# A change to a kernel

A Trainium2 kernel in raw Bass. Each change is traced through the code before it is run; then its result is given, and at the end why.

## The inputs

From the reference program:

~~~python
D_MODEL = 1024
BATCH = 1
SEQ = 512
DEPTH = 2
HEAD_DIM = 64
NSA_HEADS = 8
NSA_KV_GROUPS = 1
NSA_HPG = NSA_HEADS // NSA_KV_GROUPS
SB_HEADS = 4
SB_HEAD_DIM = 128
ROPE_THETA = 500000.0
ROT_DIM = HEAD_DIM // 4
CMP_BLOCK = 32
CMP_STRIDE = 16
CMP_HIDDEN = 256
SEL_BLOCK = 64
SEL_TOP_N = 8
WINDOW = 512
Q_BLOCK = 128
D_FF = 4 * D_MODEL
RMS_EPS = 1e-6
NSA_W = NSA_HEADS * HEAD_DIM
KV_W = NSA_KV_GROUPS * HEAD_DIM
SB_W = SB_HEADS * SB_HEAD_DIM
IN_W = NSA_W + 6 * KV_W + 3 * NSA_HEADS + 3 * SB_W + 2 * D_MODEL
GRID_W = 64
CTX_LEN = 256
N_MIXERS = 2
D_FF_2 = 4 * D_MODEL
N_MOD = 6
NORM_EPS = 1e-6
MLA_HEADS = 8
MLA_NOPE = 128
MLA_ROPE = 64
MLA_V = 128
MLA_Q_RANK = 384
MLA_KV_RANK = 256
ROPE_BASE = 10000.0
GLA_HEADS = 4
GLA_DK = D_MODEL // 2 // GLA_HEADS
GLA_DV = D_MODEL // GLA_HEADS
GLA_GATE_RANK = 16
GLA_TAU = 16.0
GLA_CHUNK = 64
_drawn_inputs = setup_inputs
def setup_inputs(seed=0):
    out = dict(first_inputs(seed))
    for name, value in second_inputs(seed + 1).items():
        if name != "x":
            out[name + "_2"] = value
    return out
def setup_inputs(seed=0):
    import zlib
    import numpy as np
    out = dict(_drawn_inputs(seed))
    spreads = {}
    factors = {'ctx_2': 2.671,
     'norm_g_2': 5.792,
     'mla_g_q_2': 8.0,
     'mla_g_kv_2': 8.0,
     'gla_b_gate_2': 6.349,
     'gla_g_o_2': 8.0}
    for name, (base, spread) in spreads.items():
        noise = np.random.default_rng([zlib.crc32(name.encode()), seed]).standard_normal(out[name].shape)
        drawn = base * np.exp(spread * noise) if base else spread * noise
        out[name] = jnp.asarray(drawn.astype(out[name].dtype))
    for name, factor in factors.items():
        out[name] = (out[name] * factor).astype(out[name].dtype)
    return out
~~~

## The kernel

This version passes the check below. Parts that the changes do not touch are left out, as marked.

~~~python
from contextlib import ExitStack, contextmanager
import numpy as np
import concourse.bass as bass
from concourse import mybir
F32 = mybir.dt.float32
F32R = mybir.dt.float32r
I32 = mybir.dt.int32
U32 = mybir.dt.uint32
ALU = mybir.AluOpType
ACT = mybir.ActivationFunctionType
AX_X = mybir.AxisListType.X
P = 128
D = 1024
KT = D // P
# ... lines 15 to 18 left out
UNIT = 2048
# ... lines 20 to 27 left out
QT = SEQ // P
UNITS_QKV = 10
# ... lines 30 to 32 left out
FF_GROUPS = 8
UNITS_FF = 4 * FF_GROUPS
# ... lines 35 to 37 left out
ADA_W = U_ADA * 256 // FF_GROUPS
# ... lines 39 to 93 left out
def load_unit(sp, k, n, src, width=UNIT, it=0, per=0):
    if n >= 2:
        sp.wait_ge(k.w_hi, n - 1 + per * it)
        sp.wait_ge(k.w_lo, n - 1 + per * it)
    sp.dma_start(k.raw[:, n % 2, 0:width], src).then_inc(k.w_loaded[n % 2], 16)
def split_hi(act, k, n, used=None, width=UNIT, it=0, per=0):
    act.wait_ge(k.w_loaded[n % 2], 16 * (n // 2 + 1) + 8 * per * it)
    if used is not None:
        act.wait_ge(*used)
    act.activation(k.whi[:, slot(k, n), 0:width], k.raw[:, n % 2, 0:width], ACT.Copy).then_inc(k.w_hi, 1)
def split_lo(dve, k, n, width=UNIT, it=0, per=0):
    dve.wait_ge(k.w_hi, n + 1 + per * it)
    dve.tensor_tensor(k.wlo[:, slot(k, n), 0:width], k.raw[:, n % 2, 0:width],
                      k.whi[:, slot(k, n), 0:width].bitcast(F32), ALU.subtract).then_inc(k.w_lo, 1)
def unit_ready(pe, k, n, it=0, per=0):
    pe.wait_ge(k.w_lo, n + 1 + per * it)
def mm3(pe, outs, whi, wlo, xs, start, stop):
    for c, (out, (xhi, xlo)) in enumerate(zip(outs, xs)):
        pe.matmul(out, whi, xhi, start=start, stop=False)
        pe.matmul(out, whi, xlo, start=False, stop=False)
    for out, (xhi, xlo) in zip(outs, xs):
        last = pe.matmul(out, wlo, xhi, start=False, stop=stop)
    return last
# ... lines 117 to 121 left out
def dense_tile(pe, k, outs, w_tiles, x_hi, x_lo, tok, x_wait=None, rows=None):
    for i in rows or range(len(w_tiles)):
        whi, wlo = w_tiles[i]
        if x_wait is not None:
            x_wait(i)
        xs = [(x_hi[:, i, c0:c0 + w], x_lo[:, i, c0:c0 + w]) for c0, w in chunks(tok)]
        last = mm3(pe, outs, whi, wlo, xs, i == 0, i == len(w_tiles) - 1)
# ... lines 129 to 138 left out
class Norm:
    NAMES = ("squared", "summed", "root", "column", "inverse", "spread", "gathered")
    def __init__(self, k, name, src, kt, tok, bank, it=0, sems=None, adds=None):
        self.k, self.src, self.kt, self.tok, self.bank, self.it = k, src, kt, tok, bank, it
# ... lines 143 to 167 left out
    def act_all(self, act, before=None):
        for t in range(self.kt):
            if before is not None:
# ... lines 171 to 209 left out
    def act_context_first(self, act, before=None):
        for t in range(self.kt):
            self.act_square_cols(act, t, t, SEQ, CTX)
        for t in range(self.kt):
            if before is not None:
# ... lines 215 to 235 left out
    def pe_all(self, pe, before=5):
# ... lines 237 to 263 left out
    def dve_inverse(self, dve, roots=None):
        dve.wait_ge(self.column, 1 + self.it)
        dve.reciprocal(self.nst[:, 0:self.nt], self.stat if roots is None else roots[:, 0:self.nt]).then_inc(self.inverse, 1)
class Normed:
# ... lines 268 to 270 left out
    def dve(self, dve):
# ... lines 272 to 274 left out
        def lo(t):
            dve.wait_ge(self.hi_done, np_ * (t + 1))
            for c0, w, scale, shift in self.parts:
# ... lines 278 to 280 left out
                if shift is None:
# ... lines 282 to 295 left out
    def act(self, act):
        k, n = self.k, self.norm
        np_ = len(self.parts)
        for t in range(n.kt):
            act.wait_ge(self.scaled, np_ * (t + 1))
            for c0, w, scale, shift in self.parts:
                act.activation(self.hi[:, t, c0:c0 + w], k.sqt[:, t % 2, c0:c0 + w], ACT.Identity,
                               bias=0.0 if shift is None else shift[:, t:t + 1]).then_inc(self.hi_done, 1)
# ... lines 304 to 326 left out
class Seam:
# ... lines 328 to 415 left out
    def act_h_hi(self, act, p, t):
        shift = self.parts[p][2]
        act.wait_ge(self.s["h_scaled"], KT * p + t + 1)
        act.activation(self.k.hhi[:, t, self.cols(p)], self.buffer(t, self.cols(p)), ACT.Identity,
                       bias=0.0 if shift is None else shift[:, t:t + 1]).then_inc(self.s["h_hi"], 1)
# ... lines 421 to 442 left out
            self.add(pool, p, t, "odd")
    def dve_h_scale(self, dve, p, t):
        c = self.cols(p)
        if t == 0:
            dve.wait_ge(self.s["x_rows"], p + 1)
        if t >= self.RING:
            dve.wait_ge(self.s["h_lo"], KT * p + t - self.RING + 1)
        dve.scalar_tensor_tensor(self.buffer(t, c), self.k.x[:, t, c], self.parts[p][1][:, t:t + 1], self.rows_bank(p),
                                 ALU.mult, ALU.mult).then_inc(self.s["h_scaled"], 1)
    def dve_h_lo(self, dve, p, t):
        c, shift = self.cols(p), self.parts[p][2]
        dve.wait_ge(self.s["h_hi"], KT * p + t + 1)
        src, hi, lo = self.buffer(t, c), self.k.hhi[:, t, c].bitcast(F32), self.k.hlo[:, t, c]
        if shift is None:
            dve.tensor_tensor(lo, src, hi, ALU.subtract).then_inc(self.s["h_lo"], 1)
        else:
            dve.scalar_tensor_tensor(lo, src, shift[:, t:t + 1], hi, ALU.add, ALU.subtract).then_inc(self.s["h_lo"], 1)
class ProjectHead:
    def __init__(self, k, name, stream, n0, xhi, xlo, y, tok, last_unit, parts, early, split=0, pause=8, finished=()):
        self.k, self.stream, self.n0, self.xhi, self.xlo, self.y, self.tok = k, stream, n0, xhi, xlo, y, tok
        self.last_unit, self.early, self.split, self.pause = last_unit, early, split, pause
        self.seam = Seam(k, name, y, tok, parts)
        self.n = self.seam.n
        self.ready, self.taken = k.sem(f"{name}_ready"), k.sem(f"{name}_taken")
        self.tiles, self.finished = 4 + 4 * self.n, finished
        k.turned_from = n0 + 4
    def slot(self, p, jj):
# ... lines 470 to 476 stand in the diff
        k, n0, seam = self.k, self.n0, self.seam
        keep_busy(pe, k, self.pause)
        for j in range(4):
            if j % 2 == 0:
                unit_ready(pe, k, n0 + j // 2)
            _, outs = tile_out(k, j, self.tok)
            last = dense_tile(pe, k, outs, unit_tiles(k, n0 + j // 2, 0, KT, 256, j % 2), self.xhi, self.xlo, self.tok)
            last.then_inc(self.ready, 1)
        for p in range(self.n):
            c = seam.cols(p)
            for jj in range(4):
                n = n0 + 2 + jj // 2
                if p == 0 and jj % 2 == 0:
                    unit_ready(pe, k, n)
                pe.wait_ge(self.taken, 4 * p + jj + 1)
                w = unit_tiles(k, n, 0, KT, 256, jj % 2)
                for i in range(KT):
                    if p:
                        seam.pe_step(pe, p - 1, KT * jj + i)
                    last = mm3(pe, [self.slot(p, jj)], *w[i], [(self.xhi[:, i, c], self.xlo[:, i, c])], i == 0, i == KT - 1)
                last.then_inc(self.ready, 1)
        stride = 512 * len(chunks(self.tok))
        for p in range(self.n):
            c = seam.cols(p)
            for u in range(2):
                n = n0 + 4 + u
                if p == 0:
                    unit_ready(pe, k, n)
# ... lines 505 to 510 stand in the diff
                            seam.pe_step(pe, self.n - 1, 2 * KT * u + 2 * i + odd)
# ... lines 512 to 522 stand in the diff
        hi, lo = self.early if u == 0 else (k.whi[:, slot(k, self.n0 + 5), :], k.wlo[:, slot(k, self.n0 + 5), :])
        return hi[:, a:a + P], lo[:, a:a + P]
    def act(self, act):
        k, n0, seam = self.k, self.n0, self.seam
        def take(p, j):
            count = j + 1 + (4 * p if j >= 4 else 0)
            if j < 4:
                base, _ = tile_out(k, j, self.tok)
                src, dst = k.ps[:, base:base + self.tok], self.y[:, j, 0:self.tok]
            else:
                src, dst = self.slot(p, j - 4), self.y[:, j, seam.cols(p)]
            act.wait_ge(self.ready, count)
            act.activation(dst, src, ACT.Copy).then_inc(self.taken, 1)
            act.wait_ge(self.taken, count)
            seam.act_y_square(act, p, j)
        for u in range(self.split, 2):
            split_hi(act, k, n0 + u)
        act.activation(k.tiny, k.c["ones"][:, 0:1], ACT.Sqrt)
        for j in range(4):
            take(0, j)
            if j % 2:
                split_hi(act, k, n0 + j // 2 + 2, (self.ready, j + 1))
        for j in range(4, KT):
            take(0, j)
            if j == 5:
                n = n0 + 4
                act.wait_ge(k.w_loaded[n % 2], 16 * (n // 2 + 1))
                act.activation(self.early[0], k.raw[:, n % 2, :], ACT.Copy).then_inc(k.w_hi, 1)
        seam.act_y_root(act, 0)
        for p in range(self.n):
            more = p + 1 < self.n
            if more:
                take(p + 1, 4)
            for t in range(KT):
                seam.act_x_square(act, p, t)
                if more and t == 3:
                    take(p + 1, 5)
# ... lines 560 to 565 stand in the diff
                seam.act_h_hi(act, p, t)
                if more and t == 5:
                    seam.act_y_root(act, p + 1)
    def dve(self, dve):
        k, n0, seam = self.k, self.n0, self.seam
        for u in range(self.split, 2):
            split_lo(dve, k, n0 + u)
        for j in range(4):
            seam.dve_gather(dve, 0, j)
            if j % 2:
                split_lo(dve, k, n0 + j // 2 + 2)
        for j in range(4, KT):
            seam.dve_gather(dve, 0, j)
            if j == 5:
                n = n0 + 4
                dve.wait_ge(k.w_hi, n + 1)
                dve.tensor_tensor(self.early[1], k.raw[:, n % 2, :], self.early[0].bitcast(F32),
                                  ALU.subtract).then_inc(k.w_lo, 1)
        seam.dve_y_inverse(dve, 0)
        for p in range(self.n):
            more = p + 1 < self.n
            for t in range(KT):
                seam.dve_scale(dve, p, t)
                if t % 2:
                    seam.dve_add(dve, p, t - 1)
                if more and t == 3:
                    seam.dve_gather(dve, p + 1, 4)
            if more:
                seam.dve_gather(dve, p + 1, 5)
                if p == self.n - 2:
                    dve.wait_ge(self.ready, self.tiles - 2)
                    split_first(dve, k, n0 + 5, 1)
                seam.dve_gather(dve, p + 1, 6)
            seam.dve_x_inverse(dve, p)
            for t in range(KT):
                seam.dve_h_scale(dve, p, t)
                if t:
                    seam.dve_h_lo(dve, p, t - 1)
                if more and t == 3:
                    seam.dve_gather(dve, p + 1, 7)
                if more and t == 6:
                    seam.dve_y_inverse(dve, p + 1)
            seam.dve_h_lo(dve, p, KT - 1)
# ... lines 609 to 614 stand in the diff
        dve.tensor_copy(k.whi[:, slot(k, m), 0:width], k.raw[:, m % 2, 0:width]).then_inc(k.w_hi, 1)
    for m in range(n, n + count):
        split_lo(dve, k, m, width)
def first_tiles(pe, k, n, cols, count, tok, x_wait, ready):
    outs = [tile_out(k, j, tok)[1] for j in range(count)]
    w = [unit_tiles(k, n, 0, KT, cols, j) for j in range(count)]
    keep_busy(pe, k, 3 * (tok // 256) - 1)
    for i in range(KT):
        x_wait(i)
        xs = [(k.hhi[:, i, c0:c0 + cw], k.hlo[:, i, c0:c0 + cw]) for c0, cw in chunks(tok)]
        for j in range(count):
            last = mm3(pe, outs[j], *w[j][i], xs, i == 0, i == KT - 1)
            if i == KT - 1:
                last.then_inc(ready, 1)
def stage_qkv(nc, k, b, stream, first_unit, norm):
    normed = Normed(k, "h1", norm, k.hhi, k.hlo, [(0, SEQ, b.g[:, 0, :], None)])
    ready, taken = k.sem("qkv_ready"), k.sem("qkv_taken")
    ring, tiles = 4, 2 * UNITS_QKV - 4 + 2 * QT
    n0 = first_unit
    g_taken = k.sem("g_taken")
    turned, half1, half2, rotated = k.sem("rope_turned"), k.sem("rope_cos"), k.sem("rope_sin"), k.sem("rope_done")
    gated, flipped = k.sem("gate_sigmoid"), k.sem("value_flipped")
    b.cw_loaded, b.small_loaded = [k.sem(f"cmp_w_loaded{u}") for u in range(4)], k.sem("cmp_small_loaded")
    srcs = [b.q[:, i, :] for i in range(4)] + [b.kk[:, i, :] for i in range(2)]
    dsts = [b.qr[:, i, :] for i in range(4)] + [b.kr[:, i, :] for i in range(2)]
    stored = [1, 2, 3, 4, 6, 7]
    ROPE_TILE, V_TILE, GATE_TILE = 7, 13, 14
# ... lines 642 to 644 left out
    with nc.Block() as block:
        @block.sync
        def _(sp):
# ... lines 648 to 656 left out
            for u in range(2):
                sp.wait_ge(k.w_lo, n0 + UNITS_QKV - 1 + u)
                sp.dma_start(b.cw[u], b.cw_src[u]).then_inc(b.cw_loaded[u], 16)
            sp.wait_ge(ready, tiles - QT)
# ... lines 661 to 663 left out
        def _(pe):
# ... lines 665 to 684 left out
            for u in range(1, UNITS_QKV):
                n = n0 + u
                unit_ready(pe, k, n)
                if u < UNITS_QKV - 2:
                    for m in range(2):
# ... lines 690 to 693 left out
                        last = dense_tile(pe, k, outs, unit_tiles(k, n, 0, KT, 256, m), k.hhi, k.hlo, SEQ)
                        last.then_inc(ready, 1)
                        j += 1
                else:
                    for t in range(QT):
                        pe.wait_ge(taken, j - ring + 1)
                        out = k.ps[:, (j % ring) * 512:(j % ring) * 512 + 256]
                        for i in range(KT):
                            w = (k.whi[:, n % 2, i * 256:(i + 1) * 256], k.wlo[:, n % 2, i * 256:(i + 1) * 256])
                            last = mm3(pe, [out], k.hhi[:, i, t * P:(t + 1) * P], k.hlo[:, i, t * P:(t + 1) * P],
# ... lines 704 to 707 left out
        def _(dve):
# ... lines 709 to 719 left out
            for u in range(2, 5):
                split_lo(dve, k, n0 + u)
            rotate(0)
            split_lo(dve, k, n0 + 5)
            rotate(1)
            rotate(2)
            split_lo(dve, k, n0 + 6)
            rotate(3)
            rotate(4)
            split_lo(dve, k, n0 + 7)
            rotate(5)
            split_lo(dve, k, n0 + 8)
# ... lines 732 to 741 left out
            split_lo(dve, k, n0 + 9)
# ... lines 743 to 751 left out
        def _(act):
# ... lines 753 to 772 left out
            for u in range(UNITS_QKV):
# ... lines 774 to 791 left out
                if u + 2 < UNITS_QKV:
                    split_hi(act, k, n0 + u + 2, (ready, j))
    assert tiles == 24
# ... lines 795 to 1079 left out
def stage_stick_breaking(nc, k, b, stream, n0):
# ... lines 1081 to 1085 left out
    with nc.Block() as block:
# ... lines 1087 to 1091 left out
        def _(pool):
            pool.memset(b.tot, 0.0).then_inc(s["zeroed"], 1)
            pool.wait_ge(s["zeroed"], 1)
            with pool.Fori(0, SBH) as it:
# ... lines 1096 to 1111 left out
        def head(pe, it, last_head):
# ... lines 1113 to 1132 left out
        def gate_rows(pe, m, rows):
            unit_ready(pe, k, n0)
            tiles = [(b.early_hi[:, i * 256 + m * P:i * 256 + m * P + P], b.early_lo[:, i * 256 + m * P:i * 256 + m * P + P])
                     for i in range(KT)]
            dense_tile(pe, k, [k.ps[:, 2560 + 512 * m:3072 + 512 * m]], tiles, k.hhi, k.hlo, SEQ, rows=rows)
        @block.tensor
        def _(pe):
# ... lines 1140 to 1143 left out
            for it in range(SBH):
                head(pe, it, it == SBH - 1)
        @block.vector
        def _(dve):
            for it in range(SBH):
# ... lines 1149 to 1154 left out
                if it == 0:
# ... lines 1156 to 1158 left out
                    dve.tensor_tensor(b.early_lo, k.raw[:, n0 % 2, :], b.early_hi.bitcast(F32),
                                      ALU.subtract).then_inc(k.w_lo, 1)
# ... lines 1161 to 1189 left out
        def _(act):
            stage_keys(act, 0)
            with act.Fori(0, SBH - 1) as it:
                head_a(act, it, False)
            head_a(act, SBH - 1, True)
def stage_merge(nc, k, b, stream, n0):
# ... lines 1196 to 1199 left out
    with nc.Block() as block:
# ... lines 1201 to 1205 left out
        def _(pe):
            keep_busy(pe, k, 13)
            for it in range(TURNS):
                for pr in range(PAIRS):
                    for u in range(0 if it or pr else 1, 3):
                        n = n0 + 3 * pr + u
                        unit_ready(pe, k, n, it, per)
                        for g in range(2 if u == 2 else 1):
                            for m in range(2):
# ... lines 1215 to 1225 left out
                                if u < 2:
                                    w, xh, xl = unit_tiles(k, n, 0, KT, 256, m), k.hhi, k.hlo
# ... lines 1228 to 1236 left out
        def _(act):
            split_hi(act, k, n0 + 1)
            def turn(it, last_turn):
                for pr in range(PAIRS):
                    base = PAIRS * it + pr
                    for u in range(3):
# ... lines 1243 to 1258 left out
                        if not (last_turn and 3 * pr + u + 2 > per):
                            n = n0 + 3 * pr + u + 2 + per * it
                            split_hi(act, k, n, (s["ready"], 8 * base + (2, 4, 8)[u] - 2) if n > n0 + 2 else None)
# ... lines 1262 to 1264 left out
        def _(dve):
            split_lo(dve, k, n0 + 1)
            def turn(it, last_turn):
                for pr in range(PAIRS):
                    base = PAIRS * it + pr
                    for u in range(3):
# ... lines 1271 to 1290 left out
                            dve.wait_ge(s["lo_done"], 2 * base + 2)
                            dve.sem_inc(s["taken_v"], 2)
                        if not (last_turn and 3 * pr + u + 2 > per):
                            split_lo(dve, k, n0 + 3 * pr + u + 2 + per * it)
            for it in range(TURNS):
                turn(it, it == TURNS - 1)
    return n0 + UNITS_MERGE
def stage_mlp(nc, k, name, stream, n0, y, hid_hi, hid_lo, tok, post, pre, last_unit, y_norm, head=None,
              ada=None):
    names = ("ready", "relu", "squared", "hid_hi", "hid_lo", "added")
    s = {n: k.sem(f"{name}_{n}") for n in names}
    if ada:
        loaded = [k.sem(f"{name}_ada_loaded{i}") for i in range(KT)]
        names = ("latent", "scaled", "context", "summed", "out")
        m = {n: k.sem(f"{name}_ada_{n}") for n in names}
    if head is None:
        n_post = Norm(k, f"{name}_p", y, KT, tok, 1)
        res = Residual(k, f"{name}_r", n_post, k.x, post)
        n_pre = Norm(k, f"{name}_q", k.x, KT, tok, 5)
        normed = Normed(k, f"{name}_h", n_pre, k.hhi, k.hlo, pre)
    ring = 4
    T1, T2 = 4, KT
    last_u = n0 + UNITS_FF
    squares = (k.acc, k.diag)
    with nc.Block() as block:
        @block.sync
        def _(sp):
            def load_rows(it, j):
# ... lines 1319 to 1325 stand in the diff
                for j in range(KT):
                    if j == KT // 2:
                        sp.wait_ge(s["ready"], 2)
                    load_rows(0, j)
            with sp.Fori(0, FF_GROUPS - 1) as it:
                for u in range(4, 6):
                    load_unit(sp, k, n0 + u, stream(n0 + u + 4 * it), it=it, per=4)
                if ada:
                    for j in range(KT):
                        sp.wait_ge(m["latent"], KT * it + j + 1)
                        sp.wait_ge(m["scaled"], KT * it + j + 1)
                        load_rows(it + 1, j)
                for u in range(6, 8):
                    load_unit(sp, k, n0 + u, stream(n0 + u + 4 * it), it=it, per=4)
            for n in range(last_u, min(last_u + 2, last_unit)):
                load_unit(sp, k, n, stream(n))
        @block.gpsimd
        def _(pool):
            if head is None:
                res.pool(pool)
            else:
                head.pool(pool)
            if ada:
                with pool.Fori(0, FF_GROUPS) as it:
                    for j in range(1, KT):
                        pool.wait_ge(m["scaled"], KT * it + j + 1)
                        if j >= 2:
                            pool.wait_ge(m["context"], (KT - 1) * it + j - 1)
                        pool.tensor_tensor(ada.context, ada.context, ada.scaled[:, j % 2, :], ALU.add).then_inc(m["context"], 1)
        @block.tensor
        def _(pe):
            if head is None:
# ... lines 1358 to 1360 left out
                first_tiles(pe, k, n0, 256, 2, tok, lambda i: normed.pe_wait(pe, i), s["ready"])
            else:
                head.pe(pe, s["ready"])
            def sum_rows(it, quarter):
# ... lines 1365 to 1368 left out
                for c, v in [(c, v) for c in range(ADA_C) for v in range(2)][3 * quarter:3 * quarter + 3]:
                    part = (ada.latent, ada.context)[v]
# ... lines 1371 to 1374 left out
            def group(it, first, last_group=False):
                for j in range((2 if head is None else T1) if first else 0, T1 + T2):
                    u = j // 2 if j < T1 else 2 + (j - T1) // 4
                    n = n0 + u
                    if j in (0, 2, 4, 8):
                        unit_ready(pe, k, n, it, 4)
                    if j < T1:
                        if not first:
                            pe.wait_ge(s["added"], T2 * it - (T1 - 1 - j))
                    elif j < 2 * T1:
                        pe.wait_ge(s["relu"], T1 * it + (j - T1) + 1)
                    else:
                        pe.wait_ge(s["added"], T2 * it + j - 2 * T1 + 1)
                    _, outs = tile_out(k, j % ring, tok)
                    if j < T1:
                        last = dense_tile(pe, k, outs, unit_tiles(k, n, 0, KT, 256, j % 2), k.hhi, k.hlo, tok)
                    elif j == T1:
                        dense_tile(pe, k, outs, unit_tiles(k, n, 0, 4, 512, 0), hid_hi, hid_lo, tok,
                                   lambda i: pe.wait_ge(s["hid_lo"], T1 * it + i + 1), range(3))
                        first_outs = outs
                        continue
                    elif j == T1 + 1:
                        dense_tile(pe, k, outs, unit_tiles(k, n, 0, 4, 512, 1), hid_hi, hid_lo, tok, None, range(3))
                        pe.wait_ge(s["hid_lo"], T1 * it + T1)
                        dense_tile(pe, k, first_outs, unit_tiles(k, n, 0, 4, 512, 0), hid_hi, hid_lo, tok, None,
                                   range(3, 4)).then_inc(s["ready"], 1)
                        last = dense_tile(pe, k, outs, unit_tiles(k, n, 0, 4, 512, 1), hid_hi, hid_lo, tok, None, range(3, 4))
                    elif ada and j == T1 + T2 - 1:
                        for i in range(4):
                            sum_rows(it, i)
                            last = dense_tile(pe, k, outs, unit_tiles(k, n, 0, 4, 512, 3), hid_hi, hid_lo, tok, None,
                                              range(i, i + 1))
                    else:
                        last = dense_tile(pe, k, outs, unit_tiles(k, n, 0, 4, 512, (j - T1) % 4), hid_hi, hid_lo, tok)
                    last.then_inc(s["ready"], 1)
                if last_group:
                    if ada:
                        pe.wait_ge(m["out"], FF_GROUPS)
                    y_norm.pe_sum(pe)
            group(0, True)
            with pe.Fori(1, FF_GROUPS - 1) as it:
                group(it, False)
            group(FF_GROUPS - 1, False, True)
        @block.scalar
        def _(act):
            if head is None:
                n_post.act_all(act)
                n_pre.act_all(act, res.wait)
                normed.act(act)
            else:
                head.act(act)
                act.wait_ge(s["ready"], 2)
            def scale_rows(it, j):
                act.wait_ge(loaded[j], 16 * (it + 1))
                if j >= 3:
# ... lines 1430 to 1436 stand in the diff
                for j in range(T1):
                    act.wait_ge(s["ready"], (T1 + T2) * it + j + 1)
                    base, _ = tile_out(k, j % ring, tok)
                    if j >= 2:
# ... lines 1441 to 1452 stand in the diff
                if not last_group:
                    split_hi(act, k, n0 + 5, (s["ready"], (T1 + T2) * it + 12), it=it, per=4)
                if ada and not last_group:
                    take_rows(it)
            def take_rows(it):
# ... lines 1458 to 1464 stand in the diff
            for t in range(KT):
                if ada and t == KT - 1:
                    take_rows(FF_GROUPS - 1)
                act.wait_ge(s["added"], T2 * (FF_GROUPS - 1) + t + 1)
                y_norm.act_square_behind(act, t)
        @block.vector
        def _(dve):
            if head is None:
                n_post.dve_all(dve)
                res.dve(dve)
                split_first(dve, k, n0 + 1, 1)
                n_pre.dve_all(dve)
                normed.dve(dve)
            else:
                head.dve(dve)
            def latent_rows(it, j):
                dve.wait_ge(loaded[j], 16 * (it + 1))
                if j:
                    dve.wait_ge(m["latent"], KT * it + j)
                    dve.scalar_tensor_tensor(ada.latent, ada.raw[j], k.cv[:, j, 0:1], ada.latent, ALU.mult,
                                             ALU.add).then_inc(m["latent"], 1)
                else:
                    dve.wait_ge(m["summed"], it)
                    dve.tensor_scalar(ada.latent, ada.raw[0], k.cv[:, 0, 0:1], None, ALU.mult).then_inc(m["latent"], 1)
            def group(it, first, last_group):
                for j in range(T1):
                    dve.wait_ge(s["relu"], T1 * it + j + 1)
                    relu, sq = k.sqt[:, j % 2, 0:tok], squares[j % 2][:, 0:tok]
                    dve.tensor_tensor(sq, relu, relu, ALU.mult).then_inc(s["squared"], 1)
                    dve.wait_ge(s["squared"], T1 * it + j + 1)
# ... lines 1495 to 1503 stand in the diff
                    base, _ = tile_out(k, (T1 + j) % ring, tok)
                    src = k.ps[:, base:base + tok]
                    if first:
                        dve.tensor_copy(y[:, j, 0:tok], src).then_inc(s["added"], 1)
                    else:
                        dve.tensor_tensor(y[:, j, 0:tok], src, y[:, j, 0:tok], ALU.add).then_inc(s["added"], 1)
                    if ada and j < KT - T1:
                        latent_rows(it, T1 + j)
                    if j % 4 == 3 and not last_group:
                        split_lo(dve, k, n0 + 4 + j // 4, it=it, per=4)
                    if last_group and j:
                        y_norm.dve_gather(dve, j - 1)
                if last_group:
                    y_norm.dve_gather(dve, T2 - 1)
            group(0, True, False)
            with dve.Fori(1, FF_GROUPS - 1) as it:
                group(it, False, False)
            group(FF_GROUPS - 1, False, True)
    k.turned_from = NEVER
    return last_u
def stage_residual(nc, k, name, y, tok, post, norm, next_norm=None, next_unit=None, prefetch=None, reset=None, units=(), store=None):
    res = Residual(k, f"{name}_r", norm, k.x, post)
    with nc.Block() as block:
        if prefetch is not None:
            @block.sync
            def _(sp):
                prefetch(sp)
        if store is not None:
# ... lines 1532 to 1539 left out
        def _(pe):
            norm.pe_spread_columns(pe)
            if next_unit is not None:
                next_norm.pe_context_first(pe)
            elif next_norm is not None:
                next_norm.pe_all(pe)
        @block.scalar
        def _(act):
            if reset is not None:
                act.wait_ge(reset, 1)
            norm.act_root_columns(act)
            if next_unit is not None:
                next_norm.act_context_first(act, res.wait)
            elif next_norm is not None:
                next_norm.act_all(act, res.wait)
        @block.vector
        def _(dve):
            if reset is not None:
# ... lines 1558 to 1560 left out
            if next_unit is not None:
# ... lines 1562 to 1566 left out
            if next_norm is not None:
# ... lines 1568 to 1651 left out
def parts_of(b, layer, norm, tok, shift=None):
    out = []
    for v, (c0, w) in enumerate(((0, SEQ), (SEQ, CTX))):
        if c0 < tok:
            part = (c0, w, b.sc[:, 4 * layer + norm, :, v])
            out.append(part if shift is None else part + (b.mod[:, 6 * layer + shift, :, v],))
    return out
def stage_norm_dense(nc, k, name, stream, n0, n_units, width, cols, out, tok, parts, norm, split=0, after=2, before=None, beyond=0):
    normed = Normed(k, f"{name}_h", norm, k.hhi, k.hlo, parts)
    ready, taken = k.sem(f"{name}_ready"), k.sem(f"{name}_taken")
    ring, per = 4, cols // P
    with nc.Block() as block:
# ... lines 1664 to 1670 left out
        def _(pe):
            unit_ready(pe, k, n0)
            first_tiles(pe, k, n0, cols, per, tok, lambda i: normed.pe_wait(pe, i), ready)
            for j in range(per, n_units * per):
# ... lines 1675 to 1679 left out
                last = dense_tile(pe, k, outs, unit_tiles(k, n0 + j // per, 0, KT, cols, j % per), k.hhi, k.hlo, tok)
                last.then_inc(ready, 1)
        @block.vector
        def _(dve):
            if before is not None:
# ... lines 1685 to 1688 left out
            for u in range(2, n_units + beyond):
                split_lo(dve, k, n0 + u, width)
        @block.scalar
        def _(act):
            normed.act(act)
            for j in range(n_units * per):
# ... lines 1695 to 1697 left out
                if j % per == per - 1 and j // per + 2 < n_units + beyond:
                    split_hi(act, k, n0 + j // per + 2, (ready, j + 1), width)
# ... lines 1700 to 1703 left out
def mla_weights_lo(dve, k, b, n):
    dve.wait_ge(k.w_hi, n + 1)
    dve.tensor_tensor(b.mwlo, b.mraw, b.mwhi.bitcast(F32), ALU.subtract).then_inc(k.w_lo, 1)
def stage_values(nc, k, b, down, stream, n0):
    halves, added, rounded = k.sem("kr_halves"), k.sem("kr_added"), k.sem("kr_hi")
    ready, hi_done, taken = k.sem("values_ready"), k.sem("values_hi"), k.sem("values_taken")
# ... lines 1710 to 1718 left out
    with nc.Block() as block:
        @block.sync
        def _(sp):
            sp.wait_ge(k.w_lo, n0)
# ... lines 1723 to 1728 left out
        def _(pe):
            def values(first, last):
                for j in range(first, last):
# ... lines 1732 to 1735 left out
                    for i in range(2):
# ... lines 1737 to 1740 left out
                        mm = mm3(pe, [psum_tile(j)], b.raw_hi[:, i, c], b.raw_lo[:, i, c], [w], i == 0, i == 1)
# ... lines 1742 to 1762 left out
        def _(act):
            def values(first, last):
                for j in range(first, last):
                    t, g = outs[j]
                    act.wait_ge(ready, j + 1)
                    act.activation(heads_of(k.hhi, t, g), psum_tile(j).rearrange("p (h d) -> p h d", d=P), ACT.Copy,
# ... lines 1769 to 1793 left out
        def _(dve):
            def values(first, last):
                for j in range(first, last):
                    t, g = outs[j]
                    dve.wait_ge(hi_done, j + 1)
                    dve.scalar_tensor_tensor(heads_of(k.hlo, t, g), psum_tile(j).rearrange("p (h d) -> p h d", d=P),
                                             kv.nst[:, t:t + 1], heads_of(k.hhi, t, g).bitcast(F32), ALU.mult,
# ... lines 1801 to 1826 left out
def stage_latent_attention(nc, k, b, stream, n0):
# ... lines 1828 to 1878 left out
    with nc.Block() as block:
        @block.sync
        def _(sp):
            for h in range(1, MH):
                sp.wait_ge(k.w_lo, n0 + h)
# ... lines 1884 to 1890 left out
        def _(pe):
            def project(h, what):
                item = (h, what)
                if what == PROJECT[0]:
                    pe.wait_ge(k.w_lo, n0 + h + 1)
# ... lines 1896 to 1924 left out
            def values(h, pair):
# ... lines 1926 to 1932 left out
                for j in range(n):
                    t = k0 // P + j
                    vhi, vlo = k.hhi[:, h, t * P:(t + 1) * P], k.hlo[:, h, t * P:(t + 1) * P]
# ... lines 1936 to 1957 left out
        def _(dve):
# ... lines 1959 to 1993 left out
            def out_low(h):
                dve.wait_ge(s["hi_done"], h + 1)
                dve.tensor_tensor(k.hlo[:, h, :], k.ps[:, VALUES:VALUES + TOK], k.hhi[:, h, :].bitcast(F32),
# ... lines 1997 to 2031 left out
        def _(act):
# ... lines 2033 to 2061 left out
            def out_high(h):
                act.wait_ge(s["summed"], 3 * h + 3)
                act.activation(k.hhi[:, h, :], k.ps[:, VALUES:VALUES + TOK], ACT.Copy).then_inc(s["hi_done"], 1)
# ... lines 2065 to 2088 left out
def stage_gla(nc, k, b, a, stream, n0, normed):
# ... lines 2090 to 2116 left out
    with nc.Block() as block:
        @block.sync
        def _(sp):
# ... lines 2120 to 2122 left out
            with sp.Fori(0, LAST) as it:
# ... lines 2124 to 2130 left out
        def gate_products(pe, head):
            pe.wait_ge(s["small"], 32 * (head + 1))
# ... lines 2133 to 2137 left out
        def turn_p(pe, it, last_turn):
# ... lines 2139 to 2144 left out
            for t in range(6):
                if t % 2 == 0:
                    pe.wait_ge(s["added"], KT * it + 5 + t // 2)
                for i in range(KT):
                    w = (k.whi[:, V % 2, i * 256:(i + 1) * 256], k.wlo[:, V % 2, i * 256:(i + 1) * 256])
                    last = mm3(pe, [k.ps[:, V_AT[t]:V_AT[t] + 256]], k.hhi[:, i, t * P:(t + 1) * P],
                               k.hlo[:, i, t * P:(t + 1) * P], [w], i == 0, i == KT - 1)
                if t % 2:
                    last.then_inc(s["projected"], 1)
            def gate_tile(m, rows=None):
                return dense_tile(pe, k, [k.ps[:, R_AT[m]:R_AT[m] + 512]], unit_tiles(k, R, 0, KT, 256, m),
                                  k.hhi, k.hlo, SEQ, rows=rows)
# ... lines 2157 to 2219 left out
            else:
                unit_ready(pe, k, NEXT, it, 4)
                keys = lambda rows: dense_tile(pe, k, K_OUT, unit_tiles(k, NEXT, 1024, KT, P, 0), k.hhi, k.hlo, TOK, rows=rows)
                dense_tile(pe, k, Q_OUT, unit_tiles(k, NEXT, 0, KT, P, 0), k.hhi, k.hlo, SEQ).then_inc(s["projected"], 1)
# ... lines 2224 to 2247 left out
        def _(pe):
# ... lines 2249 to 2252 left out
            for i in range(KT):
                normed.pe_wait(pe, i)
                by_row = lambda outs, tiles, tok: dense_tile(pe, k, outs, tiles, k.hhi, k.hlo, tok, rows=[i])
# ... lines 2256 to 2263 left out
            with pe.Fori(0, LAST) as it:
# ... lines 2265 to 2267 left out
        def _(pool):
# ... lines 2269 to 2272 left out
            with pool.Fori(0, GH) as it:
# ... lines 2274 to 2277 left out
        def gate_bias(dve, head):
            for d in range(2):
                dve.wait_ge(s["gated"], 2 * head + d + 1)
                dve.tensor_scalar(g[d], k.ps[:, 2048 + 1024 * d:2048 + 1024 * d + TOK], b.bias[:, d:d + 1], None,
                                  ALU.add).then_inc(s["biased"], 1)
        def turn_v(dve, it, last_turn):
# ... lines 2284 to 2292 left out
            for d in range(2):
# ... lines 2294 to 2297 left out
                if d == 0:
                    dve.tensor_tensor(chunked(tail[0]), total.to_broadcast([P, NCH, CH]), chunked(cum[0]),
                                      ALU.subtract).then_inc(s["ends"], 1)
                    split_lo(dve, k, R, it=it, per=4)
# ... lines 2302 to 2311 left out
            split_lo(dve, k, NEXT, it=it, per=4)
            for d, mask in enumerate((k.c["gla_f"], k.c["gla_b"])):
                dve.wait_ge(s["attended"], 2 * it + d + 1)
                link(dve.tensor_scalar(att[d], k.ps[:, PS_A[d]:PS_A[d] + SEQ], BIG, -BIG, ALU.min, ALU.max))
                tiles = att[d].rearrange("p (t q) -> p t q", q=P)
                link(dve.tensor_tensor(tiles, tiles, mask.unsqueeze(1).to_broadcast([P, QT, P]), ALU.mult))
# ... lines 2318 to 2330 left out
            if not last_turn:
                split_lo(dve, k, OUT, it=it, per=4)
# ... lines 2333 to 2353 left out
            for m in range(KT):
# ... lines 2355 to 2357 left out
                if m == 0:
                    split_lo(dve, k, OUT + 1, it=it, per=4)
            assert n == CHAIN
        @block.vector
        def _(dve):
            normed.dve(dve)
            split_lo(dve, k, V)
            gate_bias(dve, 0)
            dve.wait_ge(s["reset"], 2)
            with dve.Fori(0, LAST) as it:
# ... lines 2368 to 2374 left out
        def take_q(act, head):
            act.wait_ge(s["projected"], TILES * head + 1)
            act.activation(b.q, Q_OUT[0], ACT.Copy, scale=float(P ** -0.5)).then_inc(s["taken_q"], 1)
        def take_k(act, head):
            act.wait_ge(s["projected"], TILES * head + 2)
            act.activation(b.k, k.ps[:, 1024:1024 + TOK], ACT.Copy).then_inc(s["taken_k"], 1)
        def turn_a(act, it, last_turn):
# ... lines 2382 to 2397 left out
            split_hi(act, k, R, (s["added"], KT * it + KT), it=it, per=4)
# ... lines 2399 to 2408 left out
            split_hi(act, k, NEXT, (s["projected"], P0 + 5), it=it, per=4)
# ... lines 2410 to 2416 left out
            if not last_turn:
                split_hi(act, k, OUT, (s["projected"], P0 + 7), it=it, per=4)
# ... lines 2419 to 2432 left out
            if not last_turn:
                take_k(act, it + 1)
                split_hi(act, k, V + 4, (s["projected"], P0 + 9), it=it, per=4)
                act.wait_ge(s["lo_done"], 2 * it + 2)
            else:
                split_hi(act, k, OUT + 1, (s["projected"], P0 + 7), it=it, per=4)
        @block.scalar
        def _(act):
# ... lines 2441 to 2444 left out
            split_hi(act, k, V)
            take_q(act, 0)
            take_k(act, 0)
            with act.Fori(0, LAST) as it:
# ... lines 2449 to 2451 left out
def second_block(nc, k, a, b):
    at = k.at
    stream = lambda n: a["stream"][DEPTH * UNITS_1 + n]
    k.hhi, k.hlo = at("h_hi_2", [P, KT, TOK], F32R, 60), at("h_lo_2", [P, KT, TOK], F32R, 84)
# ... lines 2456 to 2477 left out
    with k.sem_scope():
# ... lines 2479 to 2485 left out
        mla_o = ProjectHead(k, "mla_o", stream, n, k.hhi, k.hlo, y, TOK, UNITS_2, per_part,
# ... lines 2487 to 2501 left out
    n = stage_gla(nc, k, c, a, stream, n, Normed(k, "gate1_h", gate_norm, k.hhi, k.hlo, parts_of(b, 1, 0, TOK, 0)))
# ... lines 2503 to 2507 left out
def second_arrays(g, a):
# ... lines 2509 to 2514 left out
    a["ada_w"] = np.stack([g["ada_w_2"][l].reshape(KT, P, FF_GROUPS, ADA_W).transpose(2, 0, 1, 3).reshape(FF_GROUPS * KT, P, ADA_W)
# ... lines 2516 to 2554 left out
def first_block(nc, k, a):
    at = k.at
    b = Bag()
    k.hhi, k.hlo = at("h_hi_1", [P, KT, SEQ], F32R, 60), at("h_lo_1", [P, KT, SEQ], F32R, 76)
# ... lines 2559 to 2600 left out
    ada = Bag()
    ada.raw = []
    for kb in (145, 191):
        raw = at(f"ada_raw{kb}", [P, KT // 2, ADA_W], F32, kb)
        ada.raw = [*ada.raw, *(raw[:, i, :] for i in range(KT // 2))]
    ada.latent, ada.context = at("ada_latent", [P, ADA_W], F32, 177), at("ada_context", [P, ADA_W], F32, 180)
    ada.scaled = at("ada_scaled", [P, 2, ADA_W], F32, 183)
    y = at("y1", [P, KT, SEQ], F32, 161)
    hid_hi, hid_lo = at("hid_hi1", [P, 4, SEQ], F32R, 129), at("hid_lo1", [P, 4, SEQ], F32R, 137)
    with nc.Fori(0, DEPTH) as layer, k.sem_scope():
        stream = lambda n: a["stream"][layer * UNITS_1 + n]
        ada.layer, ada.src = layer, lambda n: a["ada_w"][layer, n]
# ... lines 2613 to 2626 left out
        n = stage_mlp(nc, k, "ff", stream, n + 4, y, hid_hi, hid_lo, SEQ, None, None, UNITS_1, ff_norm, wo, ada)
# ... lines 2628 to 2630 left out
        def prefetch(sp):
            for sem in (*k.w_loaded, k.w_hi, k.w_lo):
# ... lines 2633 to 2651 left out
def build(nc, a):
    with ExitStack() as es:
# ... lines 2654 to 2660 left out
        def sem_scope(*more):
            outer = k.scope
            with ExitStack() as stack:
                k.scope = (stack, [])
                yield
                with nc.Block() as block:
                    @block.sync
                    def _(sp):
                        for s in [*k.scope[1], *more]:
# ... lines 2670 to 2680 left out
        k.w_hi, k.w_lo = sem("w_hi"), sem("w_lo")
        k.ps = es.enter_context(nc.psum_tensor("ps", [P, 4096], F32))[:]
# ... lines 2683 to 2704 left out
def mlp_units(w1, w2):
    out = []
    for g in range(FF_GROUPS):
# ... lines 2708 to 2751 left out
~~~

## The check

Each version is built for the chip and then run in the instruction-level simulator with its race detector on. The run must end, and the outputs must be finite and agree with the reference within bounds. A version can fail by a data race, a semaphore race, a deadlock, NaN or inf, wrong values, a read of memory that it has not written, or a refusal by the build. The simulator fills memory that was never written with NaN and refuses most reads of bytes that still belong to an earlier tile. The race detector takes semaphore waits and drains, with what follows from them, as order. Queue order serves between TensorE's matmuls and transposes, except in the row-tile case below; on another engine it does not order a compute instruction's write after an earlier compute instruction's read, whatever the distance. It also counts as data races, when nothing orders them, two engines on one PSUM bank and 32-partition quadrant, reads included; two matmuls from different row tiles of one tiling mode into one bank and quadrant; and two Pool instructions in which different Q7 cores both read or both write the same 16 partitions, the cores being counted from each operand's start partition. A wait on an engine's compute instruction covers its earlier compute instructions. Most reads of SBUF or PSUM bytes last written under another tensor's name are refused, padding included.

## Change 1, to the kernel above

~~~diff
--- before.py
+++ after.py
@@ -470,7 +470,7 @@
         a = jj * 512 * len(chunks(self.tok))
         return self.k.ps[:, a:a + 256]
     def sync(self, sp):
-        for n in range(self.n0 + 2, min(self.n0 + 4 + 2, self.last_unit)):
+        for n in range(self.n0 + 2, self.n0 + 7):
             load_unit(sp, self.k, n, self.stream(n))
         self.k.clear(sp, self.finished)
     def pe(self, pe, ready):
@@ -505,6 +505,17 @@
                     pe.wait_ge(self.taken, self.tiles - 2 + 2 * u)
                 elif u == 0 and p == 2:
                     seam.pe_wait(pe, p, KT - 1)
+                def product(i, m):
+                    a = (2 * u + m) * stride + c.start
+                    w = self.first_weights(u, i, m)
+                    last = mm3(pe, [k.ps[:, a:a + 256]], *w, [(k.hhi[:, i, c], k.hlo[:, i, c])], i == 0, i == KT - 1)
+                    if p == self.n - 1 and i == KT - 1:
+                        last.then_inc(ready, 1)
+                if p == self.n - 1 and u == 1:
+                    for m in range(2):
+                        for i in range(KT):
+                            product(i, m)
+                    continue
                 for i in range(KT):
                     if p == 0:
                         for odd in range(2):
@@ -512,11 +523,7 @@
                     if u == 0:
                         seam.pe_wait(pe, p, i)
                     for m in range(2):
-                        a = (2 * u + m) * stride + c.start
-                        w = self.first_weights(u, i, m)
-                        last = mm3(pe, [k.ps[:, a:a + 256]], *w, [(k.hhi[:, i, c], k.hlo[:, i, c])], i == 0, i == KT - 1)
-                        if p == self.n - 1 and i == KT - 1:
-                            last.then_inc(ready, 1)
+                        product(i, m)
     def first_weights(self, u, i, m):
         k = self.k
         a = i * 256 + m * P
@@ -560,6 +567,8 @@
             if more:
                 take(p + 1, 6)
             seam.act_x_root(act, p)
+            if not more:
+                split_hi(act, k, n0 + 6, (self.ready, self.tiles))
             for t in range(KT):
                 if more and t == 2:
                     take(p + 1, 7)
@@ -609,6 +618,7 @@
     def pool(self, pool):
         for p in range(self.n):
             self.seam.pool_adds(pool, p)
+        split_lo(pool, self.k, self.n0 + 6)
 def split_first(dve, k, n, count=2, width=UNIT):
     for m in range(n, n + count):
         dve.wait_ge(k.w_loaded[m % 2], 16 * (m // 2 + 1))
@@ -1319,7 +1329,7 @@
                 sp.dma_start(ada.raw[j], ada.src(KT * it + j)).then_inc(loaded[j], 16)
             if head is not None:
                 head.sync(sp)
-            for n in range(n0 + 2, n0 + 4):
+            for n in range(n0 + (2 if head is None else 3), n0 + 4):
                 load_unit(sp, k, n, stream(n))
             if ada:
                 sp.wait_ge(head.ready, head.tiles)
@@ -1430,7 +1440,7 @@
                     act.wait_ge(m["context"], (KT - 1) * it + j - 2)
                 dst = ada.scaled[:, j % 2, :] if j else ada.context
                 act.activation(dst, ada.raw[j], ACT.Copy, scale=k.cv[:, j, 1:2]).then_inc(m["scaled"], 1)
-            def group(it, last_group):
+            def group(it, last_group, first=False):
                 def hidden_hi(j):
                     act.wait_ge(s["relu"], T1 * it + j + 1)
                     act.activation(hid_hi[:, j, 0:tok], k.sqt[:, j % 2, 0:tok], ACT.Square).then_inc(s["hid_hi"], 1)
@@ -1441,12 +1451,12 @@
                         act.wait_ge(s["hid_lo"], T1 * it + j - 1)
                     act.activation(k.sqt[:, j % 2, 0:tok], k.ps[:, base:base + tok], ACT.Relu).then_inc(s["relu"], 1)
                     hidden_hi(j)
-                    if j % 2:
+                    if j == 3 or j == 1 and not first:
                         split_hi(act, k, n0 + j // 2 + 2, (s["ready"], (T1 + T2) * it + j + 1), it=it, per=4)
-                    if ada and j < 3:
+                    if ada and j < 3 and not first:
                         scale_rows(it, j)
                 if ada:
-                    for j in range(3, KT):
+                    for j in range(0 if first else 3, KT):
                         scale_rows(it, j)
                 if not last_group:
                     split_hi(act, k, n0 + 4, (s["ready"], (T1 + T2) * it + 8), it=it, per=4)
@@ -1458,7 +1468,9 @@
                 act.wait_ge(m["summed"], it + 1)
                 act.activation(k.mod[:, bass.ds((FF_GROUPS * ada.layer + it) * 2 * ADA_C, 2 * ADA_C)],
                                k.ps[:, 3584:3584 + 2 * ADA_C], ACT.Copy).then_inc(m["out"], 1)
-            with act.Fori(0, FF_GROUPS - 1) as it:
+            if head is not None:
+                group(0, False, True)
+            with act.Fori(0 if head is None else 1, FF_GROUPS - 1) as it:
                 group(it, False)
             group(FF_GROUPS - 1, True)
             y_norm.act_table(act)
@@ -1495,9 +1507,12 @@
                     dve.wait_ge(s["hid_hi"], T1 * it + j + 1)
                     dve.tensor_tensor(hid_lo[:, j, 0:tok], sq, hid_hi[:, j, 0:tok].bitcast(F32),
                                       ALU.subtract).then_inc(s["hid_lo"], 1)
-                    if j % 2:
+                    if j == 3 or j == 1 and not (first and head is not None):
                         split_lo(dve, k, n0 + j // 2 + 2, it=it, per=4)
-                    if ada:
+                    if ada and not first:
+                        latent_rows(it, j)
+                if ada and first:
+                    for j in range(T1):
                         latent_rows(it, j)
                 for j in range(T2):
                     dve.wait_ge(s["ready"], (T1 + T2) * it + T1 + j + 1)
~~~

### Trace

1. Hunks in order.
- `ProjectHead.sync`: loads `n0+2..n0+6` (was to `n0+5`, capped by `last_unit`); `k.raw`, `w_loaded`.
- `ProjectHead.pe`: the products move into `product(i, m)`; for the last part and `u == 1`, `m` becomes the outer loop; PSUM, `ready`.
- `ProjectHead.act`: adds `split_hi(act, k, n0 + 6, (self.ready, self.tiles))` after the last `act_x_root`; `k.whi`, `w_hi`.
- `ProjectHead.pool`: adds `split_lo(pool, self.k, self.n0 + 6)`; `k.wlo`, `w_lo`.
- `stage_mlp` sync: starts at FF unit 3 when there is a head.
- `stage_mlp` act: the first group is peeled, its split of FF unit 2 is dropped, `scale_rows` goes after the tile loop, and the `Fori` starts at 1.
- `stage_mlp` vector: the first group drops the split of FF unit 2; `latent_rows` moves after the tile loop.

2. Unit numbers. Write h for the head's `n0`. The head owns h..h+3, and in the first block the stage is called with `n + 4`, so FF units 0..3 are h+4..h+7. The early buffers hold h+4, `split_first` makes h+5, and h+6 is the new early split. FF unit 3 is h+7.

3. Loads. `load_unit(h+6)` waits for `w_hi` and `w_lo` at h+5, so units through h+4 are split and `raw[(h+6)%2]` is free. The stage then loads h+7 after both reach h+6, so h+5 is split. Each unit is loaded once. FF has 32 units after the head, so losing the `min` against `last_unit` costs nothing. `k.clear` follows one more load, whose waits concern h+4 alone, split early in the head.

4. Does the new `whi` write hit weights still in use? The body of `slot` is left out. `k.turned_from = n0 + 4`, and the old `split_first` of h+5 waits only for `tiles - 2`, which ends use of h+2. That fits h+5 taking h+2's slot and h+6 taking h+3's. With n = 2, tiles = 12; the last head tile (p = 1, jj = 3) gives 12 and ends h+3. The wait on `tiles` covers that reuse.

5. Can that wait hang Activation? The last tile needs `taken` at 4n, which is `take(n-2, 7)`; that is issued before the last part. Moreover `take(n-1, 7)` itself waits for ready = 4n + 4 = tiles, and precedes the new split. No cycle.

6. `w_hi` now comes from Activation (h+4), Vector (h+5), Activation (h+6). Can h+6 overtake h+5? Vector runs `split_first(h+5)` in part n-2, before `dve_gather(p + 1, 6)`. The part n-1 norm needs that gather, then `dve_y_inverse`, `dve_scale` and `act_x_square`; the Activation split stands after `act_x_root` of part n-1. A wait on Vector's later work covers its earlier instructions, so h+5's copy and subtraction precede h+6's increment. The bodies of `act_x_root` and its sums are left out, but the data chain is clear. Closed.

7. Operands of the Pool subtraction: `k.raw`, `k.whi` viewed as F32, and `k.wlo`, all SBUF. The Trainium skill's GPSIMD page allows SBUF elementwise work and forbids PSUM, and no PSUM appears. Raw is loaded and `whi` written before `w_hi` reaches h+7, which Pool awaits. The old `wlo` reader, h+3, finished before `tiles`. The Trainium skill does not say anything on F32R outputs from Pool specifically.

8. PE order. For the last part and u = 1, `m = 0` runs all eight rows, then `m = 1`. The h rows were all awaited at u = 0. Increments stay 1, 2 from u = 0 and 3, 4 from u = 1. The start and stop flags still go by i = 0 and i = 7. Part 0's `pe_step` is untouched because n is at least 2 (SEQ 512 in 256-column parts). Closed.

9. `w_lo` has the same question one unit later. Its increments are: Vector h+5, Pool h+6, Vector h+7. Is h+7's increment ordered after Pool's h+6? Vector at first-group j = 3 runs `split_lo(dve, k, n0 + j // 2 + 2)`, that is h+7. It waits for `w_hi` at h+8, from Activation's `split_hi` of h+7.

10. That `split_hi` needs `w_loaded` for h+7 and `s["ready"]` at 4. The h+7 load asks for `w_lo` at h+6, which h+5's Vector increment supplies; Pool's h+6 would make h+7. Ready 4 is PE's last `product`, which needs FF units 0 and 1 only. Activation's h+6 `whi` is ordered first, but Pool's subtraction is merely released by it.

11. Does another path lead from Pool's `split_lo` to Vector's? The split is the last instruction of `head.pool`, so waits on the seam's adds cover only earlier Pool work. Later Pool work is the context add. `scale_rows` waits on `context`, but in the first group all `scale_rows` stand after Activation's j = 3 split, and Vector's `latent_rows` stand after its j = 3 split. `relu`, `hid_hi` and `hid_lo` involve PE, Activation and Vector only. No path is found.

12. The waiting side. PE in first-group j = 4 calls `unit_ready(pe, k, n0 + 2...)`, that is `w_lo >= h+7`. Starting at h+6, either Pool's h+6 or Vector's h+7 increment reaches this value. Vector's split needs ready 4, not ready 5, so it does not depend on PE passing that wait. If Pool lags, Vector's increment releases PE on `wlo` that Pool is still writing. The load of h+8 also waits for `w_lo >= h+7`, and could overwrite `raw[(h+6)%2]` under Pool's read.

13. The previous code had both subtractions on Vector, with waits between, so the count named the unit. The Activation peel is otherwise consistent: group 0 takes h+7 at j = 3, and the loop from 1 takes both units. The delayed row work forms no cycle: `scaled` for j needs `context` at j - 2, whose Pool add needs earlier rows only; PE's row sums come at the final tile.

14. Weighing. Slots, loads, `w_hi` and deadlock close. What remains is the shared `w_lo`: two engines increment it unordered, and a PE wait can be met by either. In a typical schedule Pool finishes well before, so values would probably be right, but the detector judges order, not timing. The forecast is a semaphore race on `w_lo`, reached at the first FF group in the first block.

Verdict before the run: it fails with a semaphore race (chance of passing: 14 in 100).

### Result

The version failed with a semaphore race.

~~~text
SemaphoreRace: DVE (I-6764) increments semaphore 103:w_lo from 29 to 30 and is not ordered after SP (I-17079)'s wait for it >= 29, which can be met by Pool (I-4905) (incremented it to 29) and also by this update: on hardware the wait may pass after either.
~~~

## Trying a fix

Steps 9 to 12 found this fault: with h = 22, Pool's `split_lo` of unit 28 makes `w_lo` 29, Vector's of unit 29 makes 30, and SP's wait for 29 guards unit 30's load. Vector must await Pool's count before its increment, which also protects PE.

~~~diff
--- before.py
+++ after.py
@@ -1508,4 +1508,6 @@
                     dve.tensor_tensor(hid_lo[:, j, 0:tok], sq, hid_hi[:, j, 0:tok].bitcast(F32),
                                       ALU.subtract).then_inc(s["hid_lo"], 1)
+                    if j == 3 and first and head is not None:
+                        dve.wait_ge(k.w_lo, n0 + 3)
                     if j == 3 or j == 1 and not (first and head is not None):
                         split_lo(dve, k, n0 + j // 2 + 2, it=it, per=4)
~~~

Vector's increment to `n0 + 4` now follows Pool's to `n0 + 3`, so both SP's and PE's waits for `n0 + 3` name Pool's subtraction alone. Pool needs the head's adds and Activation's earlier split, neither behind Vector's fourth tile, so no cycle appears. The guard leaves a stage without a head alone. The remaining risk is a hidden fault in the moved row work or in left-out slot and clear code. Chance of passing: 85 in 100.

The patched version passed the check.

The run confirms that the wait closes the race in the check; the patched version was not run on a chip. It cures the fault and keeps every part of the change, but gives up Vector running ahead of Pool at that tile. "Vector must await Pool's count" is too strong: Activation waiting for `n0 + 3` before its j = 3 `split_hi` would also order Vector, through `w_hi`.

## Why change 1 failed

The message supplies the rule: a wait that either of two unordered updates can meet is a race. In the kernel before the change both subtractions stood on Vector, in unit order, so the count named the unit.

A chip could be harmed (not run): a new unit could go into the half of `raw` that Pool still reads, and PE's `unit_ready` could pass before `wlo` is complete. The code settles this.

The trace in hindsight. Steps 9 to 12 hold and decided it. Step 14 stressed the PE wait; the message names the SP wait that step 12 also listed. Step 14's "first block" is likely but not printed in the message.

Step 4 rested on the left-out `slot`, and step 6 on left-out seam bodies; step 7 left the F32R output from Pool open. The patched version keeps those lines and passed, which settles them for the check only. The overwrite of `raw` in step 12 has the same cause, and the added wait closes it too.

When one of several increments by 1 of a counting semaphore moves to another engine, check every wait on that semaphore that the waiter's earlier waits do not already meet: each increment that the wait does not count must be ordered after the wait or after the increments that it counts, since a wait that either engine's increment can meet does not tell which engine has finished.
